# A change to a kernel

A Trainium2 kernel in raw Bass. Each change is traced through the code before it is run; then its result is given, and at the end why.

## The inputs

From the reference program:

~~~python
D_MODEL = 1024
BATCH = 1
SEQ = 256
DEPTH = 2
N_EVEN = (DEPTH + 1) // 2
N_ODD = DEPTH // 2
BLOCK = 128
EPS = 1e-6
MLA_HEADS = 8
MLA_NOPE = 64
MLA_ROPE = 32
MLA_V = 64
MLA_Q_RANK = 256
MLA_KV_RANK = 128
ROPE_THETA = 10000.0
DIL_HEADS = 8
DIL_HD = 64
DIL_PATTERNS = ((128, 1), (512, 4), (2048, 16))
DIFF_HEADS = 4
DIFF_HD = 64
SB_HEADS = 8
SB_HD = 64
REL_BUCKETS = 32
REL_MAX_DIST = 2048
REL_MAPS = 8
D_FF = 2816
N_EXPERTS = 8
TOP_K = 2
D_FF_EXPERT = 3584
MLA_IN = MLA_Q_RANK + MLA_KV_RANK + MLA_ROPE
EVEN_IN = MLA_IN + 3 * DIL_HEADS * DIL_HD
EVEN_MIX = MLA_HEADS * MLA_V + DIL_HEADS * DIL_HD
DIFF_W = DIFF_HEADS * 2 * DIFF_HD
ODD_IN = 3 * DIFF_W + 3 * SB_HEADS * SB_HD
ODD_MIX = DIFF_W + SB_HEADS * SB_HD
kernel_name = 'hybrid_mla_dilated_diff_stickbreak_moe'
F32 = jnp.float32
~~~

The reference program's inputs, by name, type and shape:

~~~text
x: float32 [1, 256, 1024]
c: float32 [1, 1024]
rel_bias: float32 [32, 8]
ada_mix_w: float32 [2, 1024, 3072]
ada_mix_b: float32 [2, 3072]
mix_pre_g: float32 [2, 1024]
mix_post_g: float32 [2, 1024]
ada_ffn_w: float32 [2, 1024, 3072]
ada_ffn_b: float32 [2, 3072]
ffn_pre_g: float32 [2, 1024]
ffn_post_g: float32 [2, 1024]
e_w_in: float32 [1, 1024, 1952]
e_q_norm_g: float32 [1, 256]
e_w_uq: float32 [1, 256, 768]
e_kv_norm_g: float32 [1, 128]
e_w_ukv: float32 [1, 128, 1024]
e_w_out: float32 [1, 1024, 1024]
ffn_w_gate: float32 [1, 1024, 2816]
ffn_w_up: float32 [1, 1024, 2816]
ffn_w_down: float32 [1, 2816, 1024]
o_w_in: float32 [1, 1024, 3072]
diff_lq1: float32 [1, 64]
diff_lk1: float32 [1, 64]
diff_lq2: float32 [1, 64]
diff_lk2: float32 [1, 64]
diff_sub_g: float32 [1, 128]
o_w_out: float32 [1, 1024, 1024]
router_w: float32 [1, 1024, 8]
router_b: float32 [1, 8]
moe_w_gate: float32 [1, 8, 1024, 3584]
moe_w_up: float32 [1, 8, 1024, 3584]
moe_w_down: float32 [1, 8, 3584, 1024]
~~~

## The kernel

This version passes the check below. Parts that the changes do not touch are left out, as marked.

~~~python
import math
from contextlib import ExitStack
import numpy as np
import concourse.bass as bass
from concourse import mybir
F32 = mybir.dt.float32
F32R = mybir.dt.float32r
I32 = mybir.dt.int32
U32 = mybir.dt.uint32
ACT = mybir.ActivationFunctionType
ALU = mybir.AluOpType
AX = mybir.AxisListType
P = 128
D = 1024
S = 256
KT = D // P
# ... lines 17 to 23 left out
D_FF, D_FFE, NE = 2816, 3584, 8
FB = 256
RING = 6
UNIT = 2048
UCOL = UNIT // KT
# ... lines 29 to 34 left out
EVEN_UP0 = GATE0 + 4
EVEN_OUT0 = EVEN_UP0 + 4
DENSE0 = EVEN_OUT0 + 4
DENSE_NB = D_FF // FB
ODD_IN0 = DENSE0 + 3 * DENSE_NB
ODD_OUT0 = ODD_IN0 + 12
MOE0 = ODD_OUT0 + 4
MOE_NB = D_FFE // FB
PIECES = 3 * KT
ACT_PIECES = 15
CREDIT = 8
# ... lines 46 to 80 left out
def build(nc, A, out):
    ctx = ExitStack()
    def sb(name, shape, dt=F32, scope=None):
        return (scope or ctx).enter_context(nc.sbuf_tensor(name, shape, dt))
    def sem(name):
        return ctx.enter_context(nc.semaphore(name))
    ring = [sb(f"ring{i}", [P, UNIT]) for i in range(RING)]
    k_ident, k_ones = sb("k_ident", [P, P]), sb("k_ones", [P, P])
# ... lines 89 to 92 left out
    x_sb = sb("x_sb", [P, 2, D])
    y_sb = sb("y_sb", [P, 2, D])
    xn = sb("xn", [P, 2, D])
    hT = sb("hT", [P, KT, S])
    gate_row = sb("gate_row", [P, D])
    post_row = sb("post_row", [P, D])
    ada_bg = sb("ada_bg", [P, 3 * D])
    ada_w2 = [sb(f"ada_w{i}", [P, D]) for i in range(2)]
    c_col, c_silu = sb("c_col", [P, KT]), sb("c_silu", [P, KT])
# ... lines 102 to 107 stand in the diff
    lam_s, lam_e, lam, sub_scaled = sb("lam_s", [P, 2]), sb("lam_e", [P, 2]), sb("lam", [P, 1]), sb("sub_scaled", [P, 1])
    at = ExitStack()
    ada_fg = sb("ada_fg", [P, 3 * D], scope=at)
    qT, kT = sb("qT", [P, 8, S], scope=at), sb("kT", [P, 8, S], scope=at)
    qT2, kT2 = sb("qT2", [P, 4, S], scope=at), sb("kT2", [P, 4, S], scope=at)
# ... lines 113 to 115 left out
    lat_sq, lat_v = (y_sb[:, c, :].rearrange("p (i t) -> p i t", i=4) for c in range(2))
    lat_t, lat_r = (xn[:, c, :].rearrange("p (i t) -> p i t", i=4) for c in range(2))
# ... lines 118 to 128 left out
    w_hi = [sb(f"w_hi{i}", [P, UNIT], F32R, ff) for i in range(3)]
    w_lo = [sb(f"w_lo{i}", [P, UNIT], F32R, ff) for i in range(3)]
# ... lines 131 to 136 left out
    y_tok = hT_flat.rearrange("p (c d) -> p c d", c=2)
# ... lines 138 to 144 left out
    ps = ctx.enter_context(nc.psum_tensor("ps", [P, 8, 512], F32))
    MOD_BANK, GATE_BANK, XT_BANK = (0, 5, 1, 5), (6, 6, 2, 6), (4, 0, 4, 0)
    bias_dram = nc.dram_tensor("bias_dram", (2, 8, P, TRI), F32, kind="Internal").ap()
    landed = [sem(f"landed{i}") for i in range(RING)]
    consts_in, x_in, rows_in = sem("consts_in"), sem("x_in"), sem("rows_in")
    c_ready = sem("c_ready")
    ada_unit_used, even_unit_used, odd_unit_used = sem("ada_unit_used"), sem("even_unit_used"), sem("odd_unit_used")
    ada_fg_ready, ada_bg_step, ada_bg_ready = sem("ada_fg_ready"), sem("ada_bg_step"), sem("ada_bg_ready")
    ada_bg_in = [sem(f"ada_bg_in{i}") for i in range(2)]
    mod_ps, mod_used, mod_ready, gate_ps, gate_sb = (sem(n) for n in ("mod_ps", "mod_used", "mod_ready", "gate_ps", "gate_sb"))
    c_in, early_in, ada_multiplied = sem("c_in"), sem("early_in"), sem("ada_multiplied")
    rs_var, rs_sqrt, ssq_ready, rs_done = sem("rs_var"), sem("rs_sqrt"), sem("ssq_ready"), sem("rs_done")
    xn_dve, xn_act, xT_ps, hT_dve, hT_act = sem("xn_dve"), sem("xn_act"), sem("xT_ps"), sem("hT_dve"), sem("hT_act")
    dve_chain, act_chain = sem("dve_chain"), sem("act_chain")
    bias_ps, bias_sb, bias_out, bias_in = sem("bias_ps"), sem("bias_sb"), sem("bias_out"), sem("bias_in")
    knope_ps, proj_dve, proj_act = sem("knope_ps"), sem("proj_dve"), sem("proj_act")
    lat_act, lat_ps, lat_ready, rot_ps, rope_ready = sem("lat_act"), sem("lat_ps"), sem("lat_ready"), sem("rot_ps"), sem("rope_ready")
    s_ps, s_free, s_max, p_exp, p_ready, pT_ps, pT_sb, o_ps, o_sb = (
        sem(n) for n in ("s_ps", "s_free", "s_max", "p_exp", "p_ready", "pT_ps", "pT_sb", "o_ps", "o_sb"))
# ... lines 164 to 170 stand in the diff
    class FfnSems:
        def __init__(self, name):
            self.x_hi, self.x_lo = ([sem(f"{name}_{n}{c}") for c in range(2)] for n in ("x_hi", "x_lo"))
            self.w_hi, self.w_lo, self.half_used = (sem(f"{name}_{n}") for n in ("w_hi", "w_lo", "half_used"))
            self.gu, self.silu, self.prod, self.hT_ps, self.h_hi, self.h_lo, self.down = (
                [sem(f"{name}_{n}{c}") for c in range(2)]
                for n in ("gu", "silu", "prod", "hT_ps", "h_hi", "h_lo", "down"))
    dense_s, moe_s = FfnSems("dense"), FfnSems("moe")
    pick_ready, pick_g_ready, pick_gT_ps, pick_gT_sb = sem("pick_ready"), sem("pick_g_ready"), sem("pick_gT_ps"), sem("pick_gT_sb")
    gath_ps, ytok_dve, ytok_act = ([sem(f"{n}{c}") for c in range(2)] for n in ("gath_ps", "ytok_dve", "ytok_act"))
    x_tok_dve, x_tok_act, x_tok_dve1, x_tok_act1 = (sem(n) for n in ("x_tok_dve", "x_tok_act", "x_tok_dve1", "x_tok_act1"))
    x_tok_mul = [sem(f"x_tok_mul{c}") for c in range(2)]
    scat_ps, y_added = sem("scat_ps"), sem("y_added")
    class Chain:
        def __init__(self, eng, s):
            self.eng, self.s, self.n = eng, s, 0
        def mark(self, ins):
            self.n += 1
            return ins.then_inc(self.s, 1)
        def wait(self):
            self.eng.wait_ge(self.s, self.n)
        def link(self, ins):
            self.mark(ins)
            self.wait()
    class Unit:
        def __init__(self, n):
            self.n, self.slot = n, ring[n % RING]
        def wait(self, eng, more_uses=0):
            eng.wait_ge(landed[self.n % RING], 32 * (self.n // RING + 1) + 32 * more_uses)
# ... lines 200 to 208 left out
    def bias_tiles(eng, v):
        src = bias_dram[v, 0, 0, :]
# ... lines 211 to 214 left out
    def rsqrt_act(v, r):
        rs_count["act"] += 1
        nc.scalar.wait_ge(rs_var, rs_count["act"])
        nc.scalar.activation(r, v, ACT.Sqrt).then_inc(rs_sqrt, 1)
    def rsqrt_dve(dve, chain, sums, v, t, r):
# ... lines 220 to 229 left out
        nc.vector.tensor_tensor(r, r, t, ALU.mult).then_inc(rs_done, 1)
# ... lines 231 to 233 left out
    for name, dst in (("neg_suffix", k_neg_suffix), ("neg_ones", k_neg_ones),
                      ("before", k_before), ("causal", k_causal), ("strict", k_strict), ("strict01", k_strict01),
                      ("iota", k_iota), ("cos", k_cos), ("sin", k_sin), ("rot", k_rot), ("vec_cols", vec_g), ("router_cols", rw_sb)):
# ... lines 237 to 253 left out
    def _(sp):
        sp.dma_start(c_col[:], A["c_cols"]).then_inc(c_in, 16)
        def slot_free(n):
# ... lines 257 to 259 left out
            for lo, hi, s, before in ((0, EVEN_IN0, ada_unit_used, 0), (EVEN_IN0, GATE0, even_unit_used, 0),
                                      (GATE0, EVEN_UP0, ada_unit_used, ADA_UNITS), (EVEN_UP0, DENSE0, even_unit_used, 6),
                                      (ODD_IN0, MOE0, odd_unit_used, 0)):
                if lo <= old < hi:
                    sp.wait_ge(s, before + old - lo + 1)
            if DENSE0 <= old < ODD_IN0:
                sp.wait_ge(dense_s.w_lo, CREDIT + old - DENSE0 + 1)
        def load(n, src, k):
            slot_free(n)
            w = src.shape[-1]
            dst = ring[n % RING][:, 0:k * w].rearrange("p (k n) -> p k n", k=k)
            for a in (0, k // 2):
                b = a + k // 2
                sp.dma_start(dst[:, a:b, :], src[:, a:b, :]).then_inc(landed[n % RING], 16)
        def ada(n, u):
            g, kp = u // 4, u % 4
            src = A["ada_w"][0].rearrange("(k p) n -> p k n", p=P)[:, 2 * kp:2 * kp + 2, g * D:(g + 1) * D]
            load(n, src, 2)
        for u in range(ADA_UNITS):
            ada(u, u)
            if u == 2:
                sp.dma_start(x_sb[:], A["x"][0].rearrange("(c p) d -> p c d", p=P)).then_inc(x_in, 16)
# ... lines 282 to 284 left out
        for i in range(4):
            load(EVEN_IN0 + 2 + i, cols(w_in, MLA_IN + i * UCOL), KT)
        for i in range(4):
            ada(GATE0 + i, ADA_UNITS + i)
        load(EVEN_UP0, A["e_w_uq"][0].rearrange("(k p) n -> p k n", p=P), 2)
        load(EVEN_UP0 + 1, A["e_w_ukv"][0].rearrange("p (k n) -> p k n", k=2), 2)
        for i in range(2):
            load(EVEN_UP0 + 2 + i, cols(w_in, MLA_IN + (4 + i) * UCOL), KT)
        sp.wait_ge(bias_sb, 1)
        for i in range(2):
            copies = bias_v[:, i, :].unsqueeze(1).to_broadcast([8, P, TRI])
            sp.dma_start(bias_dram[i], copies).then_inc(bias_out, 16)
        sp.wait_ge(bias_out, 32)
# ... lines 298 to 304 stand in the diff
            down = w_down.rearrange("o (g k p) d -> (o p) g k d", p=P, k=2)
            def free(idx, it):
                sp.wait_ge(lo_done, more + it * 6 + (CREDIT + idx + 1 - RING))
            def gate_up(idx, b, half, it=0):
                r = ring[(u0 + idx) % RING][:].rearrange("p (k n) -> p k n", k=4)
                s = landed[(u0 + idx) % RING]
                c0 = b * FB
                k0 = 4 * half
                src_g, src_u = gate[:, k0:k0 + 4, bass.ds(c0, FB)], up[:, k0:k0 + 4, bass.ds(c0, FB)]
                free(idx, it)
                sp.dma_start(r[:, :, 0:FB], src_g).then_inc(s, 16)
                sp.dma_start(r[:, :, FB:2 * FB], src_u).then_inc(s, 16)
            def down_rows(idx, b, it=0):
                r = ring[(u0 + idx) % RING][:].rearrange("p (k n) -> p k n", k=2)
                s = landed[(u0 + idx) % RING]
                src = down[:, bass.ds(b, 1), :, :].rearrange("p o k d -> p (o k) d")
                free(idx, it)
                for k in range(2):
                    sp.dma_start(r[:, k:k + 1, :], src[:, k:k + 1, :]).then_inc(s, 16)
            def step(s, idx, it=0):
# ... lines 325 to 332 stand in the diff
                step(2 * it + 1, 5, it)
                step(2 * it + 2, 8, it)
# ... lines 335 to 353 stand in the diff
        ada_w_k = A["ada_w"].rearrange("m (k p) n -> m p k n", p=P)
        def sub_layer(m, i, by_act):
            for n in range(PIECES + 1):
                if n < PIECES:
                    g, k = n // KT, n % KT
                    src = ada_w_k[m, :, k:k + 1, g * D:(g + 1) * D].rearrange("m p k n -> (m p) (k n)")
                    if n >= 2:
                        pool.wait_ge(ada_bg_step, 2 * PIECES * i + 2 * (n - 1))
                    nc.gpsimd.dma_start(ada_w2[n % 2][:], src).then_inc(ada_bg_in[n % 2], 16)
                if n >= 1:
# ... lines 364 to 367 left out
                    ck = c_silu[:, k:k + 1].to_broadcast([P, D])
                    done = 2 * PIECES * i + 2 * p
                    if p < by_act:
# ... lines 371 to 373 left out
                        else:
                            nc.gpsimd.tensor_tensor(acc, acc, w, ALU.add).then_inc(ada_bg_step, 2)
                    else:
                        pool.wait_ge(ada_bg_in[p % 2], 8 * PIECES * i + 16 * (p // 2 + 1))
                        if k == 0:
                            nc.gpsimd.tensor_tensor(acc, w, ck, ALU.mult).then_inc(ada_bg_step, 2)
                        else:
                            nc.gpsimd.tensor_tensor(w, w, ck, ALU.mult).then_inc(ada_bg_step, 1)
                            pool.wait_ge(ada_bg_step, done + 1)
                            nc.gpsimd.tensor_tensor(acc, acc, w, ALU.add).then_inc(ada_bg_step, 1)
# ... lines 384 to 391 left out
    def _(pe):
# ... lines 393 to 409 left out
        def gate(m):
            acc = ada_fg if m == 0 else ada_bg
            if m == 0:
                pe.wait_ge(ada_fg_ready, 3)
            for n in range(2):
                last = mm(ps[:, GATE_BANK[m] + n, :], k_ones[:], acc[:, 2 * D + n * 512:2 * D + (n + 1) * 512], start=True, stop=True)
            last.then_inc(gate_ps, 1)
            if m > 0:
                pe.wait_ge(gate_ps, m + 1)
                pe.sem_inc(mod_used, 1)
# ... lines 420 to 433 left out
        def unit(n, k):
            u = Unit(n)
            u.wait(pe)
# ... lines 437 to 460 left out
        for h in range(2):
            w = Unit(EVEN_IN0 + h)
            w.wait(pe)
# ... lines 464 to 469 left out
            last.then_inc(even_unit_used, 1)
        for i in range(4):
            if i == 2:
# ... lines 473 to 475 left out
                mm(ps[:, 2, S:2 * S], k_ones[:], lat_sq[:, 2, :], start=True, stop=True).then_inc(lat_ps, 1)
            features(EVEN_IN0 + 2 + i, 4 + i).then_inc(even_unit_used, 1)
        wq = Unit(EVEN_UP0)
        wq.wait(pe)
# ... lines 480 to 487 left out
        last.then_inc(even_unit_used, 1)
        wkv = Unit(EVEN_UP0 + 1)
        wkv.wait(pe)
# ... lines 491 to 501 left out
        last.then_inc(even_unit_used, 1)
        tokens(EVEN_UP0 + 2, 3, hT).then_inc(even_unit_used, 1)
        pe.wait_ge(proj_dve, 5)
        tokens(EVEN_UP0 + 3, 1, hT).then_inc(even_unit_used, 1)
# ... lines 506 to 521 left out
        def values(i, bank, rows, v, signal=True):
# ... lines 523 to 547 left out
        def out_projection(u0, used):
            for n in range(4):
                tokens(u0 + n, n, oT).then_inc(used, 1)
# ... lines 551 to 557 left out
        def ffn(f, u0, nb, flag=None, e=None, between=None, y_free=None):
            blk0 = 0 if e is None else e * nb
            un0 = 0 if e is None else e * (3 * nb)
            def w_ready(un):
                pe.wait_ge(f.w_hi, un + (CREDIT + 1))
                pe.wait_ge(f.w_lo, un + (CREDIT + 1))
# ... lines 564 to 590 left out
            def down(un, blk, first=False, final=False):
# ... lines 592 to 607 left out
                with_second(pe, flag, lambda: chunk(1).then_inc(f.down[1], 1), [f.down[1]])
                chunk(0).then_inc(f.down[0], 1)
# ... lines 610 to 625 left out
        pe.wait_ge(dense_s.x_hi[0], CREDIT + 1)
        pe.wait_ge(dense_s.x_lo[0], CREDIT + 1)
        ffn(dense_s, DENSE0, DENSE_NB, y_free=lambda: pe.wait_ge(gate_sb, 2))()
# ... lines 629 to 631 left out
        for i in range(12):
# ... lines 633 to 638 left out
            (tokens(ODD_IN0 + i, bank, hT) if i in (4, 5, 10, 11) else features(ODD_IN0 + i, bank)).then_inc(odd_unit_used, 1)
# ... lines 640 to 703 left out
        mm(ps[:, 1, 2 * NE:3 * NE], k_ones[:], r_mask[:, 1, :], start=False, stop=True).then_inc(pos_ps, 1)
# ... lines 705 to 746 left out
        with pe.Fori(0, NE) as e:
            last_flag, flag, next_flag = (flag_at(bass.ds(e + i, 1)) for i in range(3))
            pe.wait_ge(moe_s.h_lo[0], e * MOE_NB + CREDIT)
# ... lines 750 to 752 left out
            last_down = ffn(moe_s, MOE0, MOE_NB, flag, e, between=lambda: scatter(last_flag, e),
# ... lines 754 to 758 left out
        pe.wait_ge(moe_s.h_lo[0], NE * MOE_NB + CREDIT)
        pick_gates_T(NE)
        scatter(flag_at(slice(NE, NE + 1)), NE)
    @block.scalar
    def _(act):
        chain = Chain(act, act_chain)
        do = nc.scalar.activation
        for f in (dense_s, moe_s):
            for s in (f.w_hi, *f.silu, *f.h_hi, *f.x_hi):
                act.sem_inc(s, CREDIT)
        for s in ytok_act:
            act.sem_inc(s, CREDIT)
        for dst, src in EARLY_LOADS:
            act.dma_start(dst, src).then_inc(early_in, 16)
# ... lines 773 to 785 stand in the diff
            act.wait_ge(xT_ps, m + 1)
            act.wait_ge(mod_ready, m + 1)
            for j in (2, 3, 6, 7):
                last = do(hT[:, j, :], ps[:, XT_BANK[m] + j // 2, (j % 2) * S:(j % 2 + 1) * S], ACT.Identity,
                          scale=mod_scale[:, m, j:j + 1], bias=mod_shift[:, m, j:j + 1])
            last.then_inc(hT_act, 1)
        def multiply_pieces(a, b):
            for n in range(a, b):
# ... lines 794 to 796 left out
                do(ada_bg[:, g * D:(g + 1) * D] if k == 0 else w, w, ACT.Copy, scale=c_silu[:, k:k + 1]).then_inc(ada_multiplied, 1)
        act.wait_ge(c_in, 16)
        do(c_silu[:], c_col[:], ACT.Silu).then_inc(c_ready, 1)
        for dst, src in CONST_LOADS:
            act.dma_start(dst, src).then_inc(consts_in, 16)
        act.wait_ge(x_in, 16)
        prenorm(0)
        act.wait_ge(bias_ps, 1)
        do(bias_v, ps[0:8, 1:3, 0:TRI], ACT.Copy).then_inc(bias_sb, 1)
# ... lines 806 to 808 left out
        act.wait_ge(even_unit_used, 2)
# ... lines 810 to 814 left out
        act.wait_ge(even_unit_used, 4)
        do(qT2[:, 2:4, :], ps[:, 5, :], ACT.Copy).then_inc(proj_act, 1)
        rsqrt_act(lat_v[:, 0:2, :], lat_r[:, 0:2, :])
        multiply_pieces(7, 10)
        act.wait_ge(even_unit_used, 6)
        do(kT2[:, 2:4, :], ps[:, 7, :], ACT.Copy).then_inc(proj_act, 1)
        multiply_pieces(10, 12)
        act.wait_ge(even_unit_used, 7)
        do(qT[0:QK, 4:8, :], ps[0:QK, 6:8, :], ACT.Copy).then_inc(proj_act, 1)
        act.wait_ge(knope_ps, 1)
        do(kT[0:NOPE, 4:8, :], ps[0:NOPE, 2:4, :], ACT.Copy).then_inc(proj_act, 1)
        act.wait_ge(even_unit_used, 8)
        do(v1[:, 1, :], ps[:, 2, :], ACT.Copy).then_inc(proj_act, 1)
        multiply_pieces(12, ACT_PIECES)
        act.wait_ge(even_unit_used, 10)
        do(v2[:, :, S:2 * S], ps[:, 1, :], ACT.Copy).then_inc(proj_act, 1)
        SEG = ((0, S), (S, TRI))
        def exps(i, maps):
# ... lines 833 to 835 left out
            for m in range(maps):
                for g, (a, b) in enumerate(SEG):
                    last = do(pr[:, i % 2, m, a:b], sc[:, i % 2, m, a:b], ACT.Exp, bias=nmax[:, i % 2, m, g:g + 1],
                              accum_out=den[:, i % 2, m, g:g + 1])
            last.then_inc(p_exp, 1)
        def pT_copy(i, bank):
            act.wait_ge(pT_ps, i + 1)
            do(pt[:, i % 2, :], ps[:, bank + i % 2, 0:TRI], ACT.Copy).then_inc(pT_sb, 1)
        H0 = DIL_H + MLA_H
        for i in range(H0 + 3):
            if i < H0:
                exps(i, 1)
            if 2 <= i < H0 + 2:
                pT_copy(i - 2, 2)
            if i >= 3:
                h = i - 3
                act.wait_ge(o_ps, h + 1)
# ... lines 853 to 875 stand in the diff
            def hi(t, idx, blk, it=0):
                Unit(u0 + idx).wait(act, uses + it)
                act.wait_ge((f.half_used, f.gu[0], f.down[0])[t], blk + CREDIT)
                do(w_hi[t][:], ring[(u0 + idx) % RING][:], ACT.Copy).then_inc(f.w_hi, 1)
            def silu(blk):
                def chunk(c):
                    act.wait_ge(f.gu[c], blk + (CREDIT + 1))
                    act.wait_ge(f.prod[c], blk + CREDIT)
                    do(g_silu[:, c, :], ps[:, c, 0:FB], ACT.Silu).then_inc(f.silu[c], 1)
                with_second(act, flag, lambda: chunk(1), [f.silu[1]])
                chunk(0)
            def hidden(blk):
                def chunk(c):
                    act.wait_ge(f.hT_ps[c], blk + (CREDIT + 1))
                    act.wait_ge(f.down[c], blk + CREDIT)
                    do(h_hi[:, c, :], ps[:, 2 + c, 0:FB], ACT.Copy).then_inc(f.h_hi[c], 1)
                with_second(act, flag, lambda: chunk(1), [f.h_hi[1]])
                chunk(0)
            def step(s, idx, it=0):
                hi(0, idx, blk0 + s + 1, it)
                silu(blk0 + s)
# ... lines 897 to 904 stand in the diff
            turns = (nb - 2) // 2
            with act.Fori(0, turns) as it:
                step(2 * it + 1, 5, it)
                step(2 * it + 2, 8, it)
            for s in range(1 + 2 * turns, nb - 1):
                step(s, 2 + 3 * s)
# ... lines 911 to 923 stand in the diff
            act.wait_ge(odd_unit_used, i + 1)
            bank = ps[:, i % 8, :]
            if i in (5, 11):
                do((v1 if i == 5 else v2)[:, :, S:2 * S], bank, ACT.Copy).then_inc(proj_act, 1)
            else:
                dst = {1: qT, 3: kT, 7: qT2, 9: kT2}[i]
                do(dst[:, 2:4, :], bank, ACT.Copy, scale=HD ** -0.5 if i == 7 else 1.0).then_inc(proj_act, 1)
        act.wait_ge(lam_sum, 1)
        do(lam_e[:], lam_s[:], ACT.Exp).then_inc(lam_exp, 1)
        for j in range(DIFF_H + 3):
# ... lines 934 to 938 left out
            if j >= 3:
                h = j - 3
                act.wait_ge(o_ps, H0 + h + 1)
                do(latT[:, h, :], ps[:, 6 + h % 2, 0:S], ACT.Copy).then_inc(o_sb, 1)
                act.wait_ge(o_sb, H0 + h + 1)
                do(lat_sq[:, h, :], latT[:, h, :], ACT.Square).then_inc(dn_sq, 1)
        rsqrt_act(lat_v[:, 0:4, :], lat_r[:, 0:4, :])
        for i in range(SB_H + 2):
            if i < SB_H:
# ... lines 948 to 951 left out
                chain.link(do(t, ps[:, i % 2, 0:TRI], ACT.Abs))
                chain.link(do(t, t, ACT.Exp, scale=-1.0))
                do(t, t, ACT.Ln, bias=1.0).then_inc(z_ln, 1)
            if 1 <= i <= SB_H:
                h = i - 1
                act.wait_ge(a_sb, h + 1)
                if h >= 2:
                    act.wait_ge(so_ps, h - 1)
                do(pr[:, h % 2, 0, :], pr[:, h % 2, 1, :], ACT.Exp).then_inc(w_sb, 1)
            if i >= 2:
                h = i - 2
# ... lines 963 to 969 stand in the diff
        def gathered(s, n):
            own, other = ((x_tok_act, x_tok_dve), (x_tok_act1, x_tok_dve1))[s]
            act.wait_ge(gath_ps[s], n + (CREDIT + 1))
            act.wait_ge(moe_s.x_lo[0], n + (CREDIT + s))
            act.wait_ge(moe_s.x_lo[1], n + CREDIT)
            for j in range(4, KT):
                last = do(x_tok[:, j, :], ps[:, 1, (j - 4) * P:(j - 3) * P], ACT.Identity,
# ... lines 977 to 980 left out
            do(x_hi[:, :, s * P:(s + 1) * P], x_tok[:], ACT.Copy).then_inc(moe_s.x_hi[s], 1)
        def gathered_second(flag, n):
            with_second(act, flag, lambda: gathered(1, n), [x_tok_act1, moe_s.x_hi[1]])
        def last_outputs(flag, n):
            act.wait_ge(pick_gT_ps, n + (CREDIT + 1))
            act.wait_ge(scat_ps, n + CREDIT)
            do(pick_gT[:], ps[:, 2, :], ACT.Copy).then_inc(pick_gT_sb, 1)
            def chunk(c):
                act.wait_ge(moe_s.down[c], n * MOE_NB + CREDIT)
                do(y_tok[:, c, 512:D], ps[:, 5 + 2 * c, :], ACT.Copy).then_inc(ytok_act[c], 1)
# ... lines 991 to 995 left out
        gathered(0, 0)
        gathered_second(flag_at(slice(1, 2)), 0)
        with act.Fori(0, NE) as e:
            last_flag, flag, next_flag = (flag_at(bass.ds(e + i, 1)) for i in range(3))
            ffn(moe_s, MOE0, MOE_NB, flag, e, between=lambda: last_outputs(last_flag, e))
# ... lines 1001 to 1008 stand in the diff
        v = nc.vector
        for f in (dense_s, moe_s):
            for s in (f.w_lo, *f.prod, *f.h_lo, *f.x_lo):
                dve.sem_inc(s, CREDIT)
        for s in ytok_dve:
            dve.sem_inc(s, CREDIT)
        def normalise(m):
            dve.wait_ge(ssq_ready, ssq_count[0] + 1)
            ssq_count[0] += 1
            rsqrt_dve(dve, chain, [(ssq[:], D, rs_v[:])], rs_v[:], rs_t[:], rs_r[:])
        ssq_count = [0]
        def prenorm(m):
            normalise(m)
            v.tensor_scalar(xn[:, 0, :], x_sb[:, 0, :], rs_r[:, 0:1], None, ALU.mult).then_inc(xn_dve, 1)
        def shift_scale(m):
            dve.wait_ge(mod_ps, m + 1)
            o = ps[:, MOD_BANK[m], :]
            v.tensor_tensor(mod_shift[:, m, :], o[:, 0:KT], ada_b_col[:, m, 0:KT], ALU.add)
            chain.link(v.tensor_tensor(mod_scale[:, m, :], o[:, KT:2 * KT], ada_b_col[:, m, KT:2 * KT], ALU.add))
            v.scalar_tensor_tensor(out=mod_scale[:, m, :], in0=mod_scale[:, m, :], scalar=1.0, in1=pre_col[:, m, :],
                                   op0=ALU.add, op1=ALU.mult).then_inc(mod_ready, 1)
        def gate(m):
            dve.wait_ge(gate_ps, m + 1)
            dve.wait_ge(rows_in, 32 * (m + 1))
            o = ps[:, GATE_BANK[m]:GATE_BANK[m] + 2, :].rearrange("p b n -> p (b n)")
            v.tensor_tensor(gate_row[:], o, gate_row[:], ALU.add).then_inc(gate_sb, 1)
            dve.wait_ge(gate_sb, m + 1)
            chain.link(v.tensor_tensor(gate_row[:], gate_row[:], post_row[:], ALU.mult))
# ... lines 1037 to 1044 left out
        def ada(n, u):
            g, kp = u // 4, u % 4
            un = Unit(n)
            un.wait(dve)
            acc = ada_fg[:, g * D:(g + 1) * D]
            for i in range(2):
# ... lines 1051 to 1054 left out
                else:
                    ins = v.scalar_tensor_tensor(out=acc, in0=w, scalar=c_silu[:, k:k + 1], in1=acc, op0=ALU.mult, op1=ALU.add)
# ... lines 1057 to 1070 left out
        dve.wait_ge(even_unit_used, 2)
        chain.link(v.tensor_copy(latT[NOPE:QK, 3, :], ps[NOPE:QK, 3, 0:S]))
        dve.wait_ge(even_unit_used, 3)
# ... lines 1074 to 1082 left out
        dve.wait_ge(even_unit_used, 5)
# ... lines 1084 to 1086 left out
        dve.wait_ge(even_unit_used, 7)
# ... lines 1088 to 1090 left out
        dve.wait_ge(even_unit_used, 8)
# ... lines 1092 to 1102 left out
        v.tensor_tensor(qT[R], qT[R], rope_t[R], ALU.add).then_inc(rope_ready, 1)
        for i in range(2, 4):
            ada(GATE0 + i, ADA_UNITS + i)
        dve.wait_ge(even_unit_used, 9)
# ... lines 1107 to 1109 left out
        def scores(i, b0, biases, scale, first):
# ... lines 1111 to 1113 left out
            for m, b in enumerate(biases):
                last = v.scalar_tensor_tensor(out=sc[:, i % 2, m, :], in0=ps[:, b0 + m, 0:TRI], scalar=scale, in1=b,
                                              op0=ALU.mult, op1=ALU.add)
            last.then_inc(s_free, 1)
            dve.wait_ge(s_free, i + 1)
            for m in range(len(biases)):
                for g, (a, b) in enumerate(SEG):
                    last = v.tensor_reduce(nmax[:, i % 2, m, g:g + 1], sc[:, i % 2, m, a:b], AX.X, ALU.max, negate=True)
            last.then_inc(s_max, 1)
        def normalised(i):
            dve.wait_ge(p_exp, i + 1)
            r = rden[:, i % 2, 0, :]
            chain.link(v.reciprocal(r, den[:, i % 2, 0, :]))
            for g, (a, b) in enumerate(SEG):
                last = v.tensor_scalar(pr[:, i % 2, 0, a:b], pr[:, i % 2, 0, a:b], r[:, g:g + 1], None, ALU.mult)
            last.then_inc(p_ready, 1)
        for i in range(H0 + 1):
            if i < H0:
                if i == 0:
                    dve.wait_ge(bias_in, 32)
                b = bias[:, i, :] if i < DIL_H else k_causal[:]
# ... lines 1135 to 1165 stand in the diff
            def lo(t, idx, it=0):
                dve.wait_ge(f.w_hi, un0 + 6 * it + (idx + CREDIT + 1))
                v.tensor_tensor(w_lo[t][:], ring[(u0 + idx) % RING][:], w_hi[t][:].bitcast(F32), ALU.subtract).then_inc(f.w_lo, 1)
            def product(blk):
                def chunk(c):
                    dve.wait_ge(f.silu[c], blk + (CREDIT + 1))
                    dve.wait_ge(f.hT_ps[c], blk + CREDIT)
                    v.tensor_tensor(prod[:, c, :], ps[:, c, FB:2 * FB], g_silu[:, c, :], ALU.mult).then_inc(f.prod[c], 1)
                with_second(dve, flag, lambda: chunk(1), [f.prod[1]])
                chunk(0)
            def hidden(blk):
                def chunk(c):
                    dve.wait_ge(f.h_hi[c], blk + (CREDIT + 1))
                    v.tensor_tensor(h_lo[:, c, :], ps[:, 2 + c, 0:FB], h_hi[:, c, :].bitcast(F32), ALU.subtract).then_inc(f.h_lo[c], 1)
                with_second(dve, flag, lambda: chunk(1), [f.h_lo[1]])
                chunk(0)
            def step(s, idx, it=0, added=None):
                lo(0, idx, it)
                product(blk0 + s)
                lo(1, idx + 1, it)
                if added:
# ... lines 1187 to 1194 stand in the diff
            turns = (nb - 2) // 2
            with dve.Fori(0, turns) as it:
                step(2 * it + 1, 5, it)
                step(2 * it + 2, 8, it)
            for s in range(1 + 2 * turns, nb - 1):
                step(s, 2 + 3 * s)
# ... lines 1201 to 1212 stand in the diff
            if i in (4, 10):
                v.tensor_copy((v1 if i == 4 else v2)[:, :, 0:S], bank).then_inc(proj_dve, 1)
            elif i == 6:
                v.tensor_scalar(qT2[:, 0:2, :], bank, HD ** -0.5, None, ALU.mult).then_inc(proj_dve, 1)
            else:
                v.tensor_copy({0: qT, 2: kT, 8: kT2}[i][:, 0:2, :], bank).then_inc(proj_dve, 1)
        chain.link(v.tensor_tensor(lam_p[:], lam_in[:, 0::2, :], lam_in[:, 1::2, :], ALU.mult))
        v.tensor_reduce(lam_s[:], lam_p[:], AX.X, ALU.add).then_inc(lam_sum, 1)
        dve.wait_ge(lam_exp, 1)
        v.tensor_scalar(sub_scaled[:], vec_g[:, 3:4], 1.0 - LAM_INIT, None, ALU.mult)
        chain.link(v.scalar_tensor_tensor(out=lam[:], in0=lam_e[:, 0:1], scalar=LAM_INIT, in1=lam_e[:, 1:2],
                                          op0=ALU.add, op1=ALU.subtract))
        def difference(i):
            dve.wait_ge(p_exp, i + 1)
            chain.link(v.reciprocal(rden[:, i % 2, :, :], den[:, i % 2, :, :]))
            chain.link(v.tensor_scalar(rden[:, i % 2, 1, :], rden[:, i % 2, 1, :], lam[:], None, ALU.mult))
            for g, (a, b) in enumerate(SEG):
                chain.mark(v.tensor_scalar(pr[:, i % 2, 1, a:b], pr[:, i % 2, 1, a:b], rden[:, i % 2, 1, g:g + 1], None, ALU.mult))
            chain.wait()
# ... lines 1232 to 1245 left out
        v.scalar_tensor_tensor(out=oT[:, 0:4, :], in0=latT[:, 0:4, :], scalar=sub_scaled[:], in1=lat_r[:, 0:4, :],
                               op0=ALU.mult, op1=ALU.mult).then_inc(dn_done, 1)
        for i in range(SB_H + 1):
            if i < SB_H:
# ... lines 1250 to 1252 left out
                chain.link(v.scalar_tensor_tensor(out=sc[:, i % 2, 0, :], in0=ps[:, i % 2, 0:TRI], scalar=0.0, in1=sc[:, i % 2, 1, :],
                                                  op0=ALU.max, op1=ALU.add))
                v.tensor_tensor(sc[:, i % 2, 0, :], sc[:, i % 2, 0, :], k_strict01[:], ALU.mult).then_inc(z_sp, 1)
            if i >= 1:
                h = i - 1
                dve.wait_ge(a_ps, h + 1)
# ... lines 1259 to 1266 stand in the diff
        v.memset(two_chunks[:], 0)
        v.memset(y_sb[:], 0.0).then_inc(y_added, 1)
        dve.wait_ge(y_added, 1)
        chain.link(v.tensor_tensor(r_log[:], ps[:, 0, 0:2 * NE].rearrange("p (c n) -> p c n", c=2),
                                   rb_row[:].unsqueeze(1).to_broadcast([P, 2, NE]), ALU.add))
        for c in range(2):
            chain.mark(v.max(r_max[:, c, :], r_log[:, c, :]))
        chain.wait()
        for c in range(2):
            chain.mark(v.max_index(r_idx[:, c, :], r_max[:, c, :], r_log[:, c, :]))
        v.tensor_tensor(r_e[:], r_max[:, :, 1], r_max[:, :, 0], ALU.subtract).then_inc(router_sub, 1)
        chain.wait()
        chain.link(v.tensor_copy(r_idxf[:], r_idx[:]))
        for c in range(2):
            for m, mask in enumerate((r_m0, r_m1)):
                chain.mark(v.tensor_scalar(mask[:, c, :], k_iota[:, 0:NE], r_idxf[:, c, m:m + 1], None, ALU.is_equal))
        chain.wait()
        v.tensor_tensor(r_mask[:], r_m0[:], r_m1[:], ALU.add).then_inc(router_mask, 1)
        dve.wait_ge(router_exp, 1)
        chain.link(v.tensor_scalar(r_w0[:], r_e[:], 1.0, None, ALU.add))
# ... lines 1287 to 1290 left out
        chain.wait()
# ... lines 1292 to 1294 left out
        chain.wait()
        dve.wait_ge(router_mask, 1)
        dve.wait_ge(pos_ps, 1)
        chain.mark(v.scalar_tensor_tensor(out=slot_of[:, :, 1:1 + NE], in0=ps[:, 1, 0:2 * NE].rearrange("p (c n) -> p c n", c=2),
                                          scalar=1.0, in1=r_mask[:], op0=ALU.add, op1=ALU.mult))
        chain.mark(v.tensor_scalar(two_chunks[0:1, 1:1 + NE], ps[0:1, 1, 2 * NE:3 * NE], P + 0.5, None, ALU.is_gt))
        chain.wait()
        v.tensor_scalar(slot_of[:], slot_of[:], -1.0, None, ALU.add).then_inc(route_ready, 1)
# ... lines 1303 to 1312 left out
        def gathered(s, n):
            own, other = ((x_tok_dve, x_tok_act), (x_tok_dve1, x_tok_act1))[s]
            dve.wait_ge(gath_ps[s], n + (CREDIT + 1))
            dve.wait_ge(moe_s.x_lo[0], n + (CREDIT + s))
            dve.wait_ge(moe_s.x_lo[1], n + CREDIT)
            t = x_tok[:, 0:4, :]
            v.tensor_tensor(t, ps[:, 0, :].rearrange("p (j n) -> p j n", j=4), mod_scale[:, 3, 0:4].unsqueeze(2).to_broadcast([P, 4, P]),
                            ALU.mult).then_inc(x_tok_mul[s], 1)
            dve.wait_ge(x_tok_mul[s], n + 1)
            v.tensor_tensor(t, t, mod_shift[:, 3, 0:4].unsqueeze(2).to_broadcast([P, 4, P]), ALU.add).then_inc(own, 1)
            dve.wait_ge(own, n + 1)
            dve.wait_ge(other, n + 1)
            dve.wait_ge(moe_s.x_hi[s], n + (CREDIT + 1))
            v.tensor_tensor(x_lo[:, :, s * P:(s + 1) * P], x_tok[:], x_hi[:, :, s * P:(s + 1) * P].bitcast(F32),
                            ALU.subtract).then_inc(moe_s.x_lo[s], 1)
        def gathered_second(flag, n):
            with_second(dve, flag, lambda: gathered(1, n), [x_tok_mul[1], x_tok_dve1, moe_s.x_lo[1]])
        def last_outputs(flag, n):
            def chunk(c):
                dve.wait_ge(moe_s.down[c], n * MOE_NB + CREDIT)
                dve.wait_ge(scat_ps, n + CREDIT)
                v.tensor_copy(y_tok[:, c, 0:512], ps[:, 4 + 2 * c, :]).then_inc(ytok_dve[c], 1)
            with_second(dve, flag, lambda: chunk(1), [ytok_dve[1]])
            chunk(0)
        def add_scattered(n):
            dve.wait_ge(scat_ps, n + (CREDIT + 1))
            dve.wait_ge(y_added, n + 1)
            for c in range(2):
                last = v.tensor_tensor(y_sb[:, c, :], ps[:, 4 + 2 * c:6 + 2 * c, :].rearrange("p b n -> p (b n)"), y_sb[:, c, :], ALU.add)
# ... lines 1342 to 1344 left out
        picks(slice(1, 2))
        gathered(0, 0)
        gathered_second(flag_at(slice(1, 2)), 0)
        with dve.Fori(0, NE) as e:
            last_flag, flag, next_flag = (flag_at(bass.ds(e + i, 1)) for i in range(3))
            last_picks(e, bass.ds(e, 1))
            picks(bass.ds(e + 2, 1))
            ffn(moe_s, MOE0, MOE_NB, flag, e, between=lambda: last_outputs(last_flag, e), added=lambda: add_scattered(e))
            gathered(0, e + 1)
            gathered_second(next_flag, e + 1)
        last_picks(NE, slice(NE, NE + 1))
# ... lines 1356 to 1362 stand in the diff
    from concourse.bass_utils import run_bass_kernel_spmd
    nc = bacc.Bacc("TRN2", target_bir_lowering=False, num_devices=1)
    arrays = {name: np.ascontiguousarray(inputs[name]) for name in _INS}
    for name, mix, ffn in (("ada_w", "ada_mix_w", "ada_ffn_w"), ("ada_b", "ada_mix_b", "ada_ffn_b"),
                           ("pre_g", "mix_pre_g", "ffn_pre_g"), ("post_g", "mix_post_g", "ffn_post_g")):
# ... lines 1368 to 1387 left out
~~~

## The check

Each version is built for the chip and then run in the instruction-level simulator with its race detector on. The run must end, and the outputs must be finite and agree with the reference within bounds. A version can fail by a data race, a semaphore race, a deadlock, NaN or inf, wrong values, a read of memory that it has not written, or a refusal by the build. The simulator fills memory that was never written with NaN and refuses most reads of bytes that still belong to an earlier tile.

## Change 1, to the kernel above

~~~diff
--- before.py
+++ after.py
@@ -102,6 +102,7 @@
     ada_b_col, pre_col = sb("ada_b_col", [P, 4, 16]), sb("pre_col", [P, 4, KT])
     mod_scale, mod_shift = sb("mod_scale", [P, 4, KT]), sb("mod_shift", [P, 4, KT])
     ssq, rs_v, rs_t, rs_r = (sb(n, [P, 2]) for n in ("ssq", "rs_v", "rs_t", "rs_r"))
+    y_ssq, table = sb("y_ssq", [P, 2, 4]), sb("table", [P, 1])
     vec_g = sb("vec_g", [P, 4])
     rw_sb, rb_row = sb("rw_sb", [P, KT, NE]), sb("rb_row", [P, NE])
     lam_in, lam_p = sb("lam_in", [P, 4, HD]), sb("lam_p", [P, 2, HD])
@@ -164,7 +165,7 @@
     z_ps, z_ln, z_sp, a_ps, a_sb, w_sb, so_ps, so_sb = (
         sem(n) for n in ("z_ps", "z_ln", "z_sp", "a_ps", "a_sb", "w_sb", "so_ps", "so_sb"))
     dn_sq, dn_ps, dn_done, lam_sum, lam_exp = sem("dn_sq"), sem("dn_ps"), sem("dn_done"), sem("lam_sum"), sem("lam_exp")
-    yo_ps, y_dve, y_act, y_sq = sem("yo_ps"), sem("y_dve"), sem("y_act"), sem("y_sq")
+    y_gated = sem("y_gated")
     x_new, out_done = sem("x_new"), sem("out_done")
     router_ps, router_sub, router_exp, router_mask, pos_ps, route_ready = (
         sem(n) for n in ("router_ps", "router_sub", "router_exp", "router_mask", "pos_ps", "route_ready"))
@@ -298,7 +299,7 @@
         bias_tiles(sp, 0)
         for i in range(4):
             load(EVEN_OUT0 + i, cols(A["e_w_out"][0], i * UCOL), KT)
-        def ffn_loads(u0, nb, w_gate, w_up, w_down, lo_done, e=None):
+        def ffn_loads(u0, nb, w_gate, w_up, w_down, lo_done, older, e=None):
             more = 0 if e is None else e * (3 * nb)
             gate = w_gate.rearrange("o (k p) f -> (o p) k f", p=P)
             up = w_up.rearrange("o (k p) f -> (o p) k f", p=P)
@@ -325,8 +326,11 @@
                 gate_up(idx, s + 1, 0, it)
                 gate_up(idx + 1, s + 1, 1, it)
                 down_rows(idx + 2, s, it)
+            older(1)
             gate_up(0, 0, 0)
+            older(2)
             gate_up(1, 0, 1)
+            older(6)
             step(0, 2)
             turns = (nb - 2) // 2
             with sp.Fori(0, turns) as it:
@@ -335,19 +339,19 @@
             for s in range(1 + 2 * turns, nb - 1):
                 step(s, 2 + 3 * s)
             down_rows(3 * nb - 1, nb - 1)
-        sp.wait_ge(even_unit_used, 6 + DENSE0 - EVEN_UP0)
-        ffn_loads(DENSE0, DENSE_NB, A["ffn_w_gate"], A["ffn_w_up"], A["ffn_w_down"], dense_s.w_lo)
+        ffn_loads(DENSE0, DENSE_NB, A["ffn_w_gate"], A["ffn_w_up"], A["ffn_w_down"], dense_s.w_lo,
+                  lambda i: sp.wait_ge(even_unit_used, 6 + DENSE0 - EVEN_UP0 - 6 + i))
         for i in range(12):
             load(ODD_IN0 + i, cols(wo_in, i * UCOL), KT)
         for i in range(4):
             load(ODD_OUT0 + i, cols(A["o_w_out"][0], i * UCOL), KT)
-        sp.wait_ge(odd_unit_used, MOE0 - ODD_IN0)
         with sp.Fori(0, NE) as e:
             ex = [A[n][0][bass.ds(e, 1)] for n in ("moe_w_gate", "moe_w_up", "moe_w_down")]
-            ffn_loads(MOE0, MOE_NB, *ex, moe_s.w_lo, e)
-        sp.wait_ge(x_new, 8)
-        sp.dma_start(out[0].rearrange("(c p) d -> p c d", p=P), x_sb[:]).then_inc(out_done, 16)
-        sp.wait_ge(out_done, 16)
+            ffn_loads(MOE0, MOE_NB, *ex, moe_s.w_lo, lambda i: sp.wait_ge(odd_unit_used, MOE0 - ODD_IN0 - 6 + i), e)
+        for c in range(2):
+            sp.wait_ge(x_new, 7 + c)
+            sp.dma_start(out[0, c * P:(c + 1) * P, :], x_sb[:, c, :]).then_inc(out_done, 16)
+        sp.wait_ge(out_done, 32)
     @block.gpsimd
     def _(pool):
         pool.wait_ge(c_ready, 1)
@@ -773,13 +777,15 @@
         def load_rows(m):
             act.dma_start(gate_row[:], A["ada_b"][m:m + 1, 2 * D:3 * D].partition_broadcast(P)).then_inc(rows_in, 16)
             act.dma_start(post_row[:], A["post_g"][m:m + 1, :].partition_broadcast(P)).then_inc(rows_in, 16)
-        def sum_squares(src):
+        def sqrt_table():
+            do(table[:], k_ones[:, 0:1], ACT.Sqrt)
+        def prenorm(m):
             for c in range(2):
-                last = do(xn[:, c, :], src[:, c, :], ACT.Square, accum_out=ssq[:, c:c + 1])
+                if m > 0:
+                    act.wait_ge(x_new, 2 * (m - 1) + c + 1)
+                last = do(xn[:, c, :], x_sb[:, c, :], ACT.Square, accum_out=ssq[:, c:c + 1])
             last.then_inc(ssq_ready, 1)
             rsqrt_act(rs_v[:], rs_r[:])
-        def prenorm(m):
-            sum_squares(x_sb)
             act.wait_ge(rs_done, rs_count["act"])
             do(xn[:, 1, :], x_sb[:, 1, :], ACT.Copy, scale=rs_r[:, 1:2]).then_inc(xn_act, 1)
         def modulated(m):
@@ -853,23 +859,27 @@
                 rows = slice(64 * (h % 2), 64 * (h % 2) + HD)
                 chunk = 4 + h // 2 if h < DIL_H else (h - DIL_H) // 2
                 do(oT[rows, chunk, :], ps[rows, 4 + h % 2, 0:S], ACT.Copy).then_inc(o_sb, 1)
-        def out_half(used, n0):
-            for n in (1, 3):
+        def out_squares(used, n0, after=None):
+            sqrt_table()
+            for n in range(4):
                 act.wait_ge(used, n0 + n + 1)
-                last = do(y_sb[:, :, n * UCOL:(n + 1) * UCOL], ps[:, n, :], ACT.Copy)
-            last.then_inc(y_act, 1)
-        def residual(m):
-            sum_squares(y_sb)
-            act.wait_ge(x_new, 2 * (m + 1))
+                for c in range(2):
+                    last = do(xn[:, c, n * UCOL:(n + 1) * UCOL], ps[:, n, c * UCOL:(c + 1) * UCOL], ACT.Square,
+                              accum_out=y_ssq[:, c, n:n + 1])
+                if n == 3:
+                    last.then_inc(ssq_ready, 1)
+                if after:
+                    after(n)
+            rsqrt_act(rs_v[:], rs_r[:])
+        def output_squares(src, dst):
+            for c in range(2):
+                last = do(dst[:, c, :], src(c), ACT.Square, accum_out=ssq[:, c:c + 1])
+            last.then_inc(ssq_ready, 1)
         def next_input(m):
-            act.wait_ge(y_dve, m)
-            act.wait_ge(y_act, m)
-            residual(m - 1)
+            act.wait_ge(y_gated, m)
             load_rows(m)
             prenorm(m)
             modulated(m)
-        out_half(even_unit_used, 10)
-        next_input(1)
         def ffn(f, u0, nb, flag=None, e=None, between=None):
             blk0 = 0 if e is None else e * nb
             uses = 0 if e is None else e * (3 * nb // RING)
@@ -897,8 +907,9 @@
                 hi(1, idx + 1, blk0 + s + 1, it)
                 hidden(blk0 + s)
                 hi(2, idx + 2, blk0 + s, it)
-            hi(0, 0, blk0)
-            hi(1, 1, blk0)
+            if e is not None:
+                hi(0, 0, blk0)
+                hi(1, 1, blk0)
             if between:
                 between()
             step(0, 2)
@@ -911,13 +922,21 @@
             silu(blk0 + nb - 1)
             hidden(blk0 + nb - 1)
             hi(2, 3 * nb - 1, blk0 + nb - 1)
+        def first_weights(n):
+            if n < 2:
+                Unit(DENSE0 + n).wait(act)
+                do(w_hi[n][:], ring[(DENSE0 + n) % RING][:], ACT.Copy).then_inc(dense_s.w_hi, 1)
+        out_squares(even_unit_used, 10, first_weights)
+        next_input(1)
         act.wait_ge(hT_dve, 2)
         act.wait_ge(hT_act, 2)
         do(x_hi[:], hT[:], ACT.Copy).then_inc(dense_s.x_hi[0], 1)
         ffn(dense_s, DENSE0, DENSE_NB)
+        sqrt_table()
         act.wait_ge(dense_s.down[0], CREDIT + DENSE_NB)
         act.wait_ge(dense_s.down[1], CREDIT + DENSE_NB)
-        do(y_sb[:, 1, :], ps[:, 6:8, :], ACT.Copy).then_inc(y_act, 1)
+        output_squares(lambda c: ps[:, 4 + 2 * c:6 + 2 * c, :], xn)
+        rsqrt_act(rs_v[:], rs_r[:])
         bias_tiles(act, 1)
         next_input(2)
         for i in range(1, 12, 2):
@@ -963,7 +982,7 @@
                 act.wait_ge(so_ps, h + 1)
                 rows = slice(64 * (h % 2), 64 * (h % 2) + HD)
                 do(oT[rows, 4 + h // 2, :], ps[rows, 6 + h % 2, 0:S], ACT.Copy).then_inc(so_sb, 1)
-        out_half(odd_unit_used, 12)
+        out_squares(odd_unit_used, 12)
         next_input(3)
         act.wait_ge(router_sub, 1)
         do(r_e[:], r_e[:], ACT.Exp).then_inc(router_exp, 1)
@@ -1001,8 +1020,10 @@
             gathered(0, e + 1)
             gathered_second(next_flag, e + 1)
         last_outputs(flag_at(slice(NE, NE + 1)), NE)
+        sqrt_table()
         act.wait_ge(y_added, NE + 2)
-        residual(3)
+        output_squares(lambda c: y_sb[:, c, :], y_tok)
+        rsqrt_act(rs_v[:], rs_r[:])
     @block.vector
     def _(dve):
         chain = Chain(dve, dve_chain)
@@ -1135,31 +1156,36 @@
                 scores(i, i % 2, [b], (HD if i < DIL_H else QK) ** -0.5, 0)
             if i >= 1:
                 normalised(i - 1)
-        def out_half(used, n0):
-            for n in (0, 2):
+        def gated_columns(used, n0, after=None):
+            for n in range(4):
                 dve.wait_ge(used, n0 + n + 1)
-                last = v.tensor_copy(y_sb[:, :, n * UCOL:(n + 1) * UCOL], ps[:, n, :])
-            last.then_inc(y_dve, 1)
-        def residual(m):
+                w = slice(n * UCOL, (n + 1) * UCOL)
+                last = v.tensor_tensor(y_sb[:, :, w], ps[:, n, :].rearrange("p (c n) -> p c n", c=2),
+                                       gate_row[:, w].unsqueeze(1).to_broadcast([P, 2, UCOL]), ALU.mult)
+                if n == 3:
+                    last.then_inc(y_gated, 1)
+                if after:
+                    after(n)
+        def gated_output(src, dst):
+            for c in range(2):
+                last = v.tensor_tensor(dst[:, c, :], src(c), gate_row[:], ALU.mult)
+            last.then_inc(y_gated, 1)
+        def residual(m, gated, parts):
+            if parts:
+                dve.wait_ge(ssq_ready, ssq_count[0] + 1)
+                chain.link(v.tensor_reduce(ssq[:], y_ssq[:], AX.X, ALU.add))
             normalise(m)
+            dve.wait_ge(y_gated, m + 1)
             for c in range(2):
-                chain.mark(v.scalar_tensor_tensor(out=y_sb[:, c, :], in0=y_sb[:, c, :], scalar=rs_r[:, c:c + 1], in1=gate_row[:],
-                                                  op0=ALU.mult, op1=ALU.mult))
-            chain.wait()
-            for c in range(2):
-                v.tensor_tensor(x_sb[:, c, :], x_sb[:, c, :], y_sb[:, c, :], ALU.add).then_inc(x_new, 1)
+                v.scalar_tensor_tensor(out=x_sb[:, c, :], in0=gated[:, c, :], scalar=rs_r[:, c:c + 1], in1=x_sb[:, c, :],
+                                       op0=ALU.mult, op1=ALU.add).then_inc(x_new, 1)
             dve.wait_ge(x_new, 2 * (m + 1))
         def next_input(m):
-            dve.wait_ge(y_dve, m)
-            dve.wait_ge(y_act, m)
-            residual(m - 1)
+            residual(m - 1, y_sb, m != 2)
             prenorm(m)
             shift_scale(m)
             modulated(m)
-            gate(m)
         gate(0)
-        out_half(even_unit_used, 10)
-        next_input(1)
         def ffn(f, u0, nb, flag=None, e=None, between=None, added=None):
             blk0 = 0 if e is None else e * nb
             un0 = 0 if e is None else e * (3 * nb)
@@ -1187,8 +1213,9 @@
                     added()
                 hidden(blk0 + s)
                 lo(2, idx + 2, it)
-            lo(0, 0)
-            lo(1, 1)
+            if e is not None:
+                lo(0, 0)
+                lo(1, 1)
             if between:
                 between()
             step(0, 2, added=added)
@@ -1201,12 +1228,22 @@
             product(blk0 + nb - 1)
             hidden(blk0 + nb - 1)
             lo(2, 3 * nb - 1)
+        def first_weights(n):
+            if 1 <= n < 3:
+                dve.wait_ge(dense_s.w_hi, CREDIT + n)
+                v.tensor_tensor(w_lo[n - 1][:], ring[(DENSE0 + n - 1) % RING][:], w_hi[n - 1][:].bitcast(F32),
+                                ALU.subtract).then_inc(dense_s.w_lo, 1)
+        gated_columns(even_unit_used, 10, first_weights)
+        next_input(1)
         dve.wait_ge(dense_s.x_hi[0], CREDIT + 1)
         v.tensor_tensor(x_lo[:], hT[:], x_hi[:].bitcast(F32), ALU.subtract).then_inc(dense_s.x_lo[0], 1)
+        gate(1)
         ffn(dense_s, DENSE0, DENSE_NB)
         dve.wait_ge(dense_s.down[0], CREDIT + DENSE_NB)
-        v.tensor_copy(y_sb[:, 0, :], ps[:, 4:6, :].rearrange("p b n -> p (b n)")).then_inc(y_dve, 1)
+        dve.wait_ge(dense_s.down[1], CREDIT + DENSE_NB)
+        gated_output(lambda c: ps[:, 4 + 2 * c:6 + 2 * c, :].rearrange("p b n -> p (b n)"), y_sb)
         next_input(2)
+        gate(2)
         for i in range(0, 12, 2):
             dve.wait_ge(odd_unit_used, i + 1)
             bank = ps[:, i % 8, :]
@@ -1259,8 +1296,9 @@
                 if h >= 2:
                     dve.wait_ge(w_sb, h - 1)
                 v.tensor_tensor(pr[:, h % 2, 1, :], ps[:, 2 + h % 2, 0:TRI], k_strict[:], ALU.add).then_inc(a_sb, 1)
-        out_half(odd_unit_used, 12)
+        gated_columns(odd_unit_used, 12)
         next_input(3)
+        gate(3)
         dve.wait_ge(router_ps, 1)
         v.memset(slot_of[:], 0.0)
         v.memset(gate_of[:], 0.0)
@@ -1356,7 +1394,8 @@
         last_outputs(flag_at(slice(NE, NE + 1)), NE)
         add_scattered(NE)
         dve.wait_ge(y_added, NE + 2)
-        residual(3)
+        gated_output(lambda c: y_sb[:, c, :], xn)
+        residual(3, xn, False)
     ctx.close()
 def kernel(**inputs):
     import concourse.bacc as bacc
~~~

### Trace

1. The diff, in order.
- Allocation: adds `y_ssq` [P,2,4] and `table` [P,1]; small growth.
- Semaphores: `yo_ps, y_dve, y_act, y_sq` become `y_gated`.
- SP: `ffn_loads` takes `older`, splitting the slot wait; the output store becomes two stores.
- ACT: `sqrt_table`; `prenorm` waits on `x_new` per chunk; `out_squares` and `output_squares` read PSUM banks 0-3 and 4-7, or `y_sb`; dense first weights move into `first_weights`.
- DVE: `gated_columns` and `gated_output` read the same PSUM; `residual` multiplies by `rs_r` and adds; `gate(1)` moves after `x_lo`; first `w_lo` moves early.
- Ends: MoE output is gated into `xn`, squares go to `y_tok`.

2. Ring slots. DENSE0 - EVEN_UP0 = 8, so `older(i)` waits for `even_unit_used` at 8+i. Unit DENSE0 replaces EVEN_UP0+2, whose use is number 6+3 = 9, and `older(1)` waits for 9. `older(2)` waits for 10, and `older(6)` waits for 14, all even units. MoE: 16-6+i = 10+i; MOE0-6 is ODD_IN0+10, use 11. In later trips of `Fori` these are already met and `free` does the work. This closes.

3. First weights. ACT at n=0 waits `Unit(DENSE0)`, whose load needs even use 9; at n=1 it needs use 10. Both come before the out projection's counts 11 to 14. ACT raises `dense_s.w_hi` to CREDIT+1 and CREDIT+2. DVE at n=1 and n=2 waits for exactly those and raises `w_lo` twice. `ffn` skips two of each through `if e is not None`, so step(0,2) sees unchanged totals. ACT never waits on DVE inside that loop, so no cycle forms.

4. Do the early `w_hi` and `w_lo` writes hit live attention memory? They are in scope `ff`, which may share addresses with `at`. `ada_fg`, `qT` and `kT` have had their last even-layer use before count 11. `oT` is still read by PE for later units, but its allocation is in lines left out, so this cannot be decided here.

5. `gate_row` and `post_row`. ACT loads them after `y_gated` reaches m, which is raised by the last DVE read of `gate_row`. The new residual does not read `gate_row`. `post_row` was last read under `chain.link` in the preceding `gate`. `gate(1)` now runs after `x_lo`, still before DVE's `ffn`; PE's first down waits `gate_sb` 2. Dense hidden and gate/up banks are 0-3 while gate(1) uses 6 and 7. No cycle shows.

6. Counts. `y_gated` rises once for each m = 0..3; `residual(m)` waits m+1. ACT `prenorm(m)` waits for `x_new` 2(m-1)+1 and then +2: 1,2; 3,4; 5,6. The stores wait for 7 and 8, and `out_done` ends at 32. DVE raises `x_new` twice per residual, 8 in all. `ssq_ready` is awaited once for partial sums and again by `normalise` with the same count, before it advances. Good.

7. Operands and values. `tensor_reduce` of `y_ssq` over X gives [P,2], linked before `normalise`. `parts` is true for m=1 and m=3 of `next_input`, where `out_squares` filled all four columns; it is false for dense and final, where ACT writes `ssq` directly. The result x + (y*gate)*r equals the old (y*r*gate)+x apart from rounding. `ps[:, 4 + 2 * c:6 + 2 * c, :]` against [P,1024] has the form of the removed `ps[:, 6:8, :]` copy.

8. Other storage. ACT rewrites `ssq` only after `x_new`, so after DVE's use. Final squares into `y_tok` follow `y_added` NE+2 (one memset plus nine additions), therefore follow the last scatter. DVE writes `xn` after the last gather's `gath_ps` wait. `k_ones` has been consumed by PE before the ACT table read, ordered through `even_unit_used`; `table` has no reader.

9. The two engines in PSUM, even layer. ACT: `act.wait_ge(used, n0 + n + 1)` then Square from `ps[:, n, c * UCOL:(c + 1) * UCOL]`. DVE: `dve.wait_ge(used, n0 + n + 1)` then `v.tensor_tensor(y_sb[:, :, w], ps[:, n, :]...)`. For n=0 both waits are met by count 11 and both read bank 0 on all 128 partitions. Is anything between them an order? ACT increments `ssq_ready` only at n=3, DVE waits on it only in `residual`; `y_gated` is raised only at n=3 and is waited by ACT after its own reads. `dense_s.w_hi` at DVE n=1 orders ACT's n=0 reads only before DVE's `w_lo`, which comes after DVE has read banks 0 and 1. Thus bank 0 is read by both with no edge either way.

10. Trips n=1 to 3. DVE at n=2 waited for the w_hi of ACT's n=0, not for ACT's read of bank 2. At n=3 DVE has passed `CREDIT + 2`, which lies after ACT's bank 1 read but says nothing of bank 3. Both wait for count 14 there. The odd layer passes no `after`, so all four banks are unordered.

11. The dense output. Both wait for `down[0]` and `down[1]`; ACT squares banks 4-5 then 6-7, and DVE multiplies the same banks in the same order. Again no edge. The removed code gave bank pair 6-7 to ACT and 4-5 to DVE, and columns n=1,3 against n=0,2 in the out projection; that separation is what the change removes.

12. Is a read beside a read harmless? By address it is, since neither alters data. The Trainium skill on PSUM says otherwise for banks: two different engines among TensorE, ScalarE and VectorE on one bank and quadrant at once raise `PSUM_COLLISION`, ScalarE read with VectorE read included, and colliding reads mostly return wrong data. It asks for a semaphore by bank and quadrant. Whether the check's detector counts two reads is not printed, which leaves real room for a pass.

13. Weighing. The waits, slots, counts, values and lifetimes that are visible close. The first fault met is the unordered ACT Square and DVE multiply on bank 0 after `even_unit_used` 11, repeated in the dense and odd outputs, on a chip a bank conflict on any schedule in which they overlap. The `oT` overlap stays open and would also be a data race. The forecast is a PSUM bank conflict, with moderate confidence.

Verdict before the run: it fails with a data race (chance of passing: 45 in 100).

### Result

The version failed with a data race.

~~~text
PsumBankConflict: PSUM bank conflict (core 0): Activation READ(ps) and the earlier DVE READ(ps) both use PSUM bank 0, partitions 0-31, and nothing orders them: the earlier instruction is DVE instruction #160 and engine Activation is only synchronized with DVE instructions through #157.
Prior Instruction I-4666 : DVE TensorTensor wait:S[even_unit_used]>=11 out=[dt.float32@y_sb_set:[[2048, 128], [1024, 2], [1, 256]]] in=[dt.float32@ps_set:[[4096, 128], [1, 512]], dt.float32@gate_row_set:[[1024, 128], [0, 2], [1, 256]]] op=AluOpType.mult 
Current Instruction I-3616 : ACT Activation wait:S[even_unit_used]>=11 out=[dt.float32@xn_set:[[2048, 128], [1, 256]], dt.float32@y_ssq_set:[[8, 128], [1, 1]]] in=[dt.float32@ps_set:[[4096, 128], [1, 256]], 0, 1, 0] func=ActivationFunctionType.Square 
~~~

## Trying a fix

Step 9 found it: Activation I-3616 and DVE I-4666 both wait only for `even_unit_used` 11 and read bank 0; Activation knows DVE through #157, not #160. Steps 10 and 11 name the siblings. One repair is a per-bank edge; raising `y_gated` per read lets Square follow DVE everywhere.

~~~diff
--- before.py
+++ after.py
@@ -860,8 +860,9 @@
                 chunk = 4 + h // 2 if h < DIL_H else (h - DIL_H) // 2
                 do(oT[rows, chunk, :], ps[rows, 4 + h % 2, 0:S], ACT.Copy).then_inc(o_sb, 1)
-        def out_squares(used, n0, after=None):
+        def out_squares(used, n0, gated, after=None):
             sqrt_table()
             for n in range(4):
                 act.wait_ge(used, n0 + n + 1)
+                act.wait_ge(y_gated, gated + n + 1)
                 for c in range(2):
                     last = do(xn[:, c, n * UCOL:(n + 1) * UCOL], ps[:, n, c * UCOL:(c + 1) * UCOL], ACT.Square,
@@ -872,10 +873,11 @@
                     after(n)
             rsqrt_act(rs_v[:], rs_r[:])
-        def output_squares(src, dst):
+        def output_squares(src, dst, gated=None):
             for c in range(2):
+                if gated is not None:
+                    act.wait_ge(y_gated, gated + c + 1)
                 last = do(dst[:, c, :], src(c), ACT.Square, accum_out=ssq[:, c:c + 1])
             last.then_inc(ssq_ready, 1)
         def next_input(m):
-            act.wait_ge(y_gated, m)
             load_rows(m)
             prenorm(m)
@@ -927,5 +929,5 @@
                 Unit(DENSE0 + n).wait(act)
                 do(w_hi[n][:], ring[(DENSE0 + n) % RING][:], ACT.Copy).then_inc(dense_s.w_hi, 1)
-        out_squares(even_unit_used, 10, first_weights)
+        out_squares(even_unit_used, 10, 0, first_weights)
         next_input(1)
         act.wait_ge(hT_dve, 2)
@@ -936,5 +938,5 @@
         act.wait_ge(dense_s.down[0], CREDIT + DENSE_NB)
         act.wait_ge(dense_s.down[1], CREDIT + DENSE_NB)
-        output_squares(lambda c: ps[:, 4 + 2 * c:6 + 2 * c, :], xn)
+        output_squares(lambda c: ps[:, 4 + 2 * c:6 + 2 * c, :], xn, 4)
         rsqrt_act(rs_v[:], rs_r[:])
         bias_tiles(act, 1)
@@ -983,5 +985,5 @@
                 rows = slice(64 * (h % 2), 64 * (h % 2) + HD)
                 do(oT[rows, 4 + h // 2, :], ps[rows, 6 + h % 2, 0:S], ACT.Copy).then_inc(so_sb, 1)
-        out_squares(odd_unit_used, 12)
+        out_squares(odd_unit_used, 12, 6)
         next_input(3)
         act.wait_ge(router_sub, 1)
@@ -1163,12 +1165,10 @@
                 last = v.tensor_tensor(y_sb[:, :, w], ps[:, n, :].rearrange("p (c n) -> p c n", c=2),
                                        gate_row[:, w].unsqueeze(1).to_broadcast([P, 2, UCOL]), ALU.mult)
-                if n == 3:
-                    last.then_inc(y_gated, 1)
+                last.then_inc(y_gated, 1)
                 if after:
                     after(n)
         def gated_output(src, dst):
             for c in range(2):
-                last = v.tensor_tensor(dst[:, c, :], src(c), gate_row[:], ALU.mult)
-            last.then_inc(y_gated, 1)
+                v.tensor_tensor(dst[:, c, :], src(c), gate_row[:], ALU.mult).then_inc(y_gated, 1)
         def residual(m, gated, parts):
             if parts:
@@ -1176,5 +1176,5 @@
                 chain.link(v.tensor_reduce(ssq[:], y_ssq[:], AX.X, ALU.add))
             normalise(m)
-            dve.wait_ge(y_gated, m + 1)
+            dve.wait_ge(y_gated, (4, 6, 10, 12)[m])
             for c in range(2):
                 v.scalar_tensor_tensor(out=x_sb[:, c, :], in0=gated[:, c, :], scalar=rs_r[:, c:c + 1], in1=x_sb[:, c, :],
~~~

Each ACT read of a shared bank now waits for DVE's read: counts 1-4, 5-6 and 7-10, with 12 at the end. The last such wait also covers `load_rows`. DVE's `w_hi` waits need only ACT's earlier columns, so no cycle forms. The main risk is a hidden overlap of early `w_hi` or `w_lo` with `oT`, whose allocation is left out; a pass remains likelier than a failure. Chance of passing: 80 in 100.

The patched version passed the check.

The pass confirms that raising `y_gated` per read orders each shared bank; it was not run on a chip. It cures the fault, giving up the overlap of the two engines on one bank. "everywhere" is false: the final Square has no `y_gated` wait, and reads SBUF. "need only ACT's earlier columns" is false: `w_hi` also waits for the ring loads. The `oT` risk was a guess at left-out lines.

## Why change 1 failed

The rule that decides it comes from the check's message and the Trainium skill on PSUM: two engines on one bank and quadrant must be ordered, reads included. Before the change the banks were divided between ACT and DVE, so their reads needed no order. The skill measured wrong data from most such collisions, so on a chip the outputs could be wrong when the reads overlap (not run).

The trace in hindsight. Step 9 decided it. One reason in step 8 is false, without bearing on the fault: the dense and final `output_squares` write `ssq` with no `x_new` wait after DVE's last use of it, and what protects that use is ACT's wait on `rs_done` in the preceding `prenorm`. Steps 10 and 11 extend the fault to the remaining trips, the odd layer and the dense output; the message does not name those pairs, but the patched version orders them all. The result settles the doubt in step 12: the checker does count two reads of one bank. Step 4 left the `oT` overlap open because the allocation is left out; the patched version keeps the early `w_hi` and `w_lo` writes and passed. Step 4 also leans on a left-out line: where PE runs `gate(0)`, which reads `ada_fg`, is not printed. Step 9 is too wide where it says that DVE waits on `ssq_ready` only in `residual`: `prenorm` waits on it too, through `normalise`, but for other counts, which do not order the reads at issue. Step 3's remark that ACT never waits on DVE in that loop holds for the failing version; in the patched version ACT does, and still no cycle forms.

To carry over. When a change makes ScalarE and VectorE both read a PSUM result that was formerly divided between them by bank, look for a semaphore that orders the two reads of each bank and quadrant that they share; a shared wait on the TensorE producer orders neither reader against the other.
